# A change to a kernel

A Trainium2 kernel in raw Bass. Each change is traced through the code before it is run; then its result is given, and at the end why.

## The inputs

From the reference program:

~~~python
D_MODEL = 1024
BATCH = 1
SEQ = 1024
DEPTH = 1
MIX_WIDTH = D_MODEL
CONV_WIDTH = MIX_WIDTH // 2
CONV_GROUPS = 8
CONV_K = 3
RET_WIDTH = MIX_WIDTH - CONV_WIDTH
RET_HEADS = 4
RET_HEAD_DIM = RET_WIDTH // RET_HEADS
RET_CHUNK = 128
ROPE_BASE = 10000.0
D_FF = 4 * D_MODEL
NORM_EPS = 1e-6
IN_COLS = 3 * CONV_WIDTH + 4 * RET_WIDTH
DEPTH_2 = 2
N_MIXERS = 2
CONV_K_2 = 4
EPS = 1e-6
M_INNER = 2 * D_MODEL
M_HEADS = 4
M_DV = M_INNER // M_HEADS
M_DK = M_DV // 2
M_CHUNK = 64
R_WIDTH = 3 * D_MODEL // 2
R_BLOCKS = 8
R_BS = R_WIDTH // R_BLOCKS
LRU_C = 8.0
N_A = (DEPTH_2 + 1) // 2
N_B = DEPTH_2 // 2
_drawn_inputs = setup_inputs
def setup_inputs(seed=0):
    out = dict(first_inputs(seed))
    for name, value in second_inputs(seed + 1).items():
        if name != "x":
            out[name + "_2"] = value
    return out
def setup_inputs(seed=0):
    import zlib
    import numpy as np
    out = dict(_drawn_inputs(seed))
    spreads = {}
    factors = {'m_b_i_2': 64.0,
     'm_skip_2': 3.599,
     'r_b_a_2': 39.77,
     'r_b_x_2': 23.819,
     'm_norm_w_2': 3.074}
    for name, (base, spread) in spreads.items():
        noise = np.random.default_rng([zlib.crc32(name.encode()), seed]).standard_normal(out[name].shape)
        drawn = base * np.exp(spread * noise) if base else spread * noise
        out[name] = __import__('jax').numpy.asarray(drawn.astype(out[name].dtype))
    for name, factor in factors.items():
        out[name] = (out[name] * factor).astype(out[name].dtype)
    return out
~~~

## The kernel

This version passes the check below. Parts that the changes do not touch are left out, as marked.

~~~python
from contextlib import ExitStack
import concourse.bass as bass
from concourse import mybir
F32 = mybir.dt.float32
F32R = mybir.dt.float32r
ACT = mybir.ActivationFunctionType
ALU = mybir.AluOpType
ds = bass.ds
P = 128
D = 1024
S = 1024
KT = D // P
HALF = 512
EPS = 1e-6
# ... lines 15 to 21 stand in the diff
M_HEADS = 4
M_INNER = 2048
MT = M_INNER // P
# ... lines 25 to 28 left out
ROWS = M_HEADS * NCH
R_WIDTH = 1536
R_TILES = R_WIDTH // P
# ... lines 32 to 54 left out
    at, out = 0, {}
# ... lines 56 to 59 left out
UNIT0, UNITS = first_of(2)
PROJ0, _ = first_of(3)
AUX0, _ = first_of(4)
UNITS_OF = {row[0]: row[2] for row in PHASES}
PROJ_OF = {row[0]: row[3] for row in PHASES}
# ... lines 65 to 71 stand in the diff
       ("lam", R_TILES)]
VEC_AT = {}
# ... lines 74 to 85 left out
def from1(n):
    return n + 1
def from16(n):
    return n + 16
def build(nc, d):
    ctx = ExitStack()
    with ctx:
# ... lines 93 to 95 left out
        def sem(name):
            by_name[name] = ctx.enter_context(nc.semaphore(name))
            return by_name[name]
# ... lines 99 to 114 left out
        def place(name, shape, dt=F32, at=None):
            size = 4
            for n in shape[1:]:
                size *= n
            size = (size + 31) // 32 * 32
            where = top[0] if at is None else at
            t = nc.alloc_sbuf_tensor_at(name, list(shape), dt, offset=where)
            assert where + size <= end, (name, where + size - end)
            if at is None:
                top[0] += size
            return t, where + size
        def keep(name, shape, dt=F32):
# ... lines 127 to 133 left out
        ident = keep("ident", [P, P])
        identr = keep("identr", [P, P], F32R)
        ones = keep("ones", [P, P])
        eps = keep("eps", [P, 1])
        zero = keep("zero", [P, 1])
        onesr = keep("onesr", [P, 4], F32R)
# ... lines 140 to 144 left out
        def v(name, k=0, n=1):
            return vec[:, ds(VEC_AT[name] + k, n)]
        Ap = keep("tile_a", [P, 8 + S])
        A = Ap[:, 8:8 + S]
        B = keep("tile_b", [P, S])
        C = keep("tile_c", [P, S])
        Dt = keep("tile_d", [P, S])
        U_AT = top[0]
        Uh = keep("u_hi", [P, KT, S], F32R)
        Ul = keep("u_lo", [P, KT, S], F32R)
        V_AT = top[0]
# ... lines 156 to 158 left out
        def area(at, limit):
            cur = [at]
            def put(name, shape, dt=F32):
                t, cur[0] = place(name, shape, dt, at=cur[0])
# ... lines 163 to 168 stand in the diff
        QXh, QXl = put("qx_hi", [P, S], F32R), put("qx_lo", [P, S], F32R)
        Kth, Ktl = put("kt_hi", [P, S], F32R), put("kt_lo", [P, S], F32R)
# ... lines 171 to 178 left out
        Cp = put("conv_in", [P, 8 + S])
        put = area(V_AT, end)
        E = put("inner_e", [P, S])
# ... lines 182 to 202 left out
        cols = put("cols", [P, 5, ROWS])
        hc = put("head_cols", [P, 6, NCH])
        dlb = put("dlb", [P, ROWS])
        num = put("m_num", [P, DV])
        dcol = put("m_dcol", [P, 8])
# ... lines 208 to 241 left out
        Z3 = place("lru_z", [P, RT, S], F32, at=V_AT)[0]
        I3 = place("lru_i", [P, RT, S], F32, at=V_AT + 4 * RT * S)[0]
        PJ = ctx.enter_context(nc.psum_tensor("proj", [P, 2, 1024], F32))
# ... lines 245 to 250 stand in the diff
        w_used = [sem("w_used0"), sem("w_used1")]
        pj_full = [sem("pj_full0"), sem("pj_full1")]
# ... lines 253 to 262 stand in the diff
        rstd_ready = sem("rstd_ready")
        y_ready = sem("y_ready")
        u_rounded = sem("u_rounded")
# ... lines 266 to 268 left out
        x_scaled = sem("x_scaled")
        def use(phase, i, k):
            return slot_uses(UNIT0[phase], UNITS_OF[phase], i, k)
        def tile(phase, i, k):
            return slot_uses(PROJ0[phase], PROJ_OF[phase], i, k)
# ... lines 274 to 280 stand in the diff
        PE_SUMS = {p: (1, 3, 5, 7) if p in ("norm1", "norm4") else (7,) for p in NORMS}
        def sums_before(phase, t, by_pe):
            n = 0
            for p in NORMS:
                for u in range(1, 7):
                    if p == phase and u >= t:
                        return n
                    n += (u in PE_SUMS[p]) == by_pe
                if p == phase:
                    return n
        GREADY = dict(ret=1, conv=5, ffn=9, lru=41)
        block = ctx.enter_context(nc.Block())
        w_in = d["w_in"].rearrange("(t p) n -> p t n", p=P)
        w_out = d["w_out"].rearrange("(t p) n -> p t n", p=P)
        w_up = d["w_up"].rearrange("(t p) n -> p t n", p=P)
# ... lines 296 to 302 left out
        r_out = d["r_w_out"].rearrange("(t p) n -> p t n", p=P)
        def sems(names):
# ... lines 305 to 328 stand in the diff
                dst = raw[:, k % 2, :].rearrange("p (t n) -> p t n", n=width)[:, 0:src.shape[1], 0:src.shape[2]]
                sp.dma_start(dst, src).then_inc(w_loaded[k % 2], 16)
# ... lines 331 to 375 left out
            def head(i, last):
# ... lines 377 to 389 left out
                for k in range(2, 4):
                    load("mlstm", i, 4 + k, m_out[:, ds(i * VT, VT), k * 256:(k + 1) * 256], 256)
# ... lines 392 to 400 stand in the diff
            with sp.Fori(0, R_PAIRS) as i:
# ... lines 402 to 405 left out
                    load("lru", i, k, w[ds(i, 1), :, :].rearrange("a p (t n) -> (a p) t n", n=P), P)
# ... lines 407 to 417 stand in the diff
            pool.wait_ge(consts_r, 4)
            def split_unit(s, n):
                pool.wait_ge(w_loaded[s], 16 * n + 16)
                pool.wait_ge(w_used[s], n + 1)
                nc.gpsimd.tensor_tensor(wh[:, s, :], raw[:, s, :], zero[:, 0:1].broadcast_to([P, 1024]),
                                        ALU.add).then_inc(w_rounded, 1)
# ... lines 424 to 430 stand in the diff
                        pool.wait_ge(sq_ready, first + t + 1)
                        nc.gpsimd.tensor_tensor(C[:, :], C[:, :], (A, B)[t % 2][:, :], ALU.add) \
# ... lines 433 to 439 stand in the diff
                        nc.gpsimd.tensor_tensor(Ul[:, t, :], (A, B, C)[t % 3][:, :], Uh[:, t, :].bitcast(F32),
                                                ALU.subtract).then_inc(u_ready[1], 1)
            def split_units(first, after):
                with pool.Fori(0, (after - first) // 2 - 1) as i:
                    split_unit(1, i + first // 2)
                    split_unit(0, i + (first // 2 + 1))
                split_unit(1, after // 2 - 1)
            norm("norm1", 0)
            split_units(0, UNIT0["norm2"])
# ... lines 449 to 456 stand in the diff
                for hf in range(2):
                    tok = slice(hf * HALF, (hf + 1) * HALF)
                    pool.wait_ge(h["h_kt0hi"], 2 * i + (hf + 1))
# ... lines 460 to 490 left out
                    nc.gpsimd.tensor_tensor(I3[:, t, :], I3[:, t, :], A[:, :], ALU.mult).then_inc(l["l_ix"], 1)
# ... lines 492 to 506 left out
        def _(pe):
# ... lines 508 to 519 left out
            def start_aux(phase, i, k):
                pe.wait_ge(ax_free[k % 2], aux(phase, i, k))
# ... lines 522 to 540 left out
            def down(phase, i, k0, p0, gh, gl, kts, ready=None, closes_first=True):
                s = k0 % 2
                start_unit(phase, i, k0)
                for kt in range(kts):
                    if ready is not None:
                        pe.wait_ge(g_ready, ready + kt + 1)
                    for j in range(2):
                        if kt == 0:
                            start_tile(phase, i, p0 + j)
                        for h2 in range(2):
                            tok = slice(h2 * HALF, (h2 + 1) * HALF)
# ... lines 552 to 559 left out
            def down_rest(phase, i, k0, p0, gh, gl, kts):
                for k in range(1, 4):
# ... lines 562 to 568 stand in the diff
                own = PE_SUMS[phase]
                for t in own[:-1] + ("C",) + own[-1:]:
                    if t == "C":
                        pe.wait_ge(sq_added, sums_before(phase, 8, False))
                    else:
                        pe.wait_ge(sq_ready, first + t + 1)
# ... lines 575 to 594 stand in the diff
                up("ret", i, 1, 1)
                up("ret", i, 2, 2)
# ... lines 597 to 603 left out
                pe.wait_ge(pj_free[0], tile("ret", i, 2) + 1)
# ... lines 605 to 651 left out
            norm_sums("norm2")
            with pe.Fori(0, FF_BLOCKS) as i:
# ... lines 654 to 660 stand in the diff
            for k in range(2):
                start_unit("gate", 0, k)
                for q in range(4):
                    kt = 4 * k + q
                    pe.wait_ge(*u_wait("norm4")(kt))
                    for j in range(2):
# ... lines 667 to 673 stand in the diff
                for k in range(6):
                    up("inner", i, k, k)
# ... lines 676 to 687 left out
                    start_tile("mlstm", i, p)
# ... lines 689 to 721 left out
                    pe.wait_ge(pj_free[kk], tile("mlstm", i, 6 + kk) + 1)
# ... lines 723 to 739 left out
                    pe.wait_ge(pj_free[s], tile("mlstm", i, 6 + s) + 1)
# ... lines 741 to 809 left out
            with pe.Fori(0, R_PAIRS) as i:
# ... lines 811 to 814 left out
                for k in range(2):
                    s = k
                    start_unit("lru", i, 4 + k)
                    for t in range(RT):
# ... lines 819 to 821 left out
                        for q in qs:
                            for j in range(2):
                                tok = slice(j * HALF, (j + 1) * HALF)
# ... lines 825 to 828 left out
                        ins.then_inc(pj_full[p % 2], 1)
# ... lines 830 to 843 stand in the diff
            def fn(out, in_, func, scale=1.0, bias=0.0):
                return nc.scalar.activation(out, in_, func, bias=bias, scale=scale)
            def norm(phase):
                first = 8 * NORMS.index(phase)
                for t in range(KT):
                    if phase == "norm4":
                        act.wait_ge(x_scaled, t + 1)
                    elif phase == "norm1":
                        for s in range(2):
                            act.wait_ge(pj_free[s], tile("read", 0, 6) + 1)
                    else:
                        ph, i, p = SOURCE[phase]
                        act.wait_ge(pj_free[t % 2], tile(ph, i, p + t) + 1)
                    if t >= 3:
# ... lines 858 to 881 stand in the diff
                act.wait_ge(s, 4)
            with act.Fori(0, RET_HEADS) as i:
                for q in range(2):
                    act.wait_ge(pj_full[q], tile("ret", i, q) + 1)
# ... lines 886 to 896 left out
                act.wait_ge(pj_full[0], tile("ret", i, 2) + 1)
# ... lines 898 to 910 left out
                fn(A[:, :], AX[:, 0, :], ACT.Square).then_inc(ax_free[0], 1)
                act.wait_ge(pj_full[1], tile("ret", i, 3) + 1)
# ... lines 913 to 921 stand in the diff
                for cc in range(2):
                    p = 3 * cc
                    act.wait_ge(pj_full[p % 2], tile("conv", i, p) + 1)
                    act.wait_ge(c["c_n"], from1(2 * i + cc))
                    fn(B[:, :], PJ[:, p % 2, :], ACT.Copy).then_inc(pj_free[p % 2], 1)
                    p = 3 * cc + 2
# ... lines 928 to 936 stand in the diff
                        .then_inc(g_rounded, 1)
            norm("norm2")
# ... lines 939 to 954 left out
                act.wait_ge(pj_full[k], tile("gate", 0, k) + 1)
                fn(GR[:, k * HALF:(k + 1) * HALF], PJ[0:2 * M_HEADS, k, 0:HALF], ACT.Identity, 1.0, mbif[:, :]).then_inc(pj_free[k], 1)
            for k in range(2):
                act.wait_ge(pj_free[k], tile("gate", 0, k) + 1)
# ... lines 959 to 984 left out
            with act.Fori(0, MT // 2) as i:
                for jj in range(2):
# ... lines 987 to 989 left out
                    act.wait_ge(pj_full[s], tile("inner", i, p) + 1)
# ... lines 991 to 993 left out
                    act.wait_ge(pj_free[s], tile("inner", i, p) + 1)
# ... lines 995 to 1004 left out
                    act.wait_ge(pj_full[s], tile("inner", i, p + 1) + 1)
# ... lines 1006 to 1008 left out
                    act.wait_ge(pj_full[s], tile("inner", i, p + 2) + 1)
                    act.wait_ge(m["st_o"], from16(32 * i + 16 * jj))
                    fn(O[:, :], PJ[:, s, :], ACT.Sigmoid).then_inc(pj_free[s], 1)
                    act.wait_ge(pj_free[s], tile("inner", i, p + 2) + 1)
                    act.dma_start(o_kept[ds(j, 1), :, :].rearrange("a p s -> (a p) s"), O[:, :]) \
                        .then_inc(m["st_o"], 16)
                    act.wait_ge(m["m_zs"], from1(2 * i + (jj + 1)))
                    act.dma_start(zs_kept[ds(j, 1), :, :].rearrange("a p s -> (a p) s"), Q[:, :]) \
                        .then_inc(m["st_zs"], 16)
# ... lines 1018 to 1027 stand in the diff
            def head(i, last):
                act.wait_ge(pj_full[1], tile("mlstm", i, 0))
# ... lines 1030 to 1032 left out
                    act.wait_ge(pj_full[p % 2], tile("mlstm", i, p) + 1)
# ... lines 1034 to 1038 left out
                    act.wait_ge(pj_full[kk], tile("mlstm", i, 4 + kk) + 1)
# ... lines 1040 to 1043 left out
                    act.wait_ge(pj_full[kk], tile("mlstm", i, 6 + kk) + 1)
# ... lines 1045 to 1059 left out
                for step in range(NCH + 2):
# ... lines 1061 to 1075 left out
                    if step >= 2:
                        n = step - 2
                        act.wait_ge(h["h_y"], from1(NCH * i + (n + 1)))
                        fn(GXh[:, :, n * P:(n + 1) * P], yy[:, :].rearrange("p (t s) -> p t s", t=VT),
                           ACT.Copy).then_inc(h["h_yhi"], 1)
                if not last:
                    for u in range(4):
# ... lines 1083 to 1088 stand in the diff
            norm("norm5")
            with act.Fori(0, R_PAIRS) as i:
# ... lines 1091 to 1139 left out
        def _(dve):
            raise_starts(dve, "dve")
            V = nc.vector
            def tt(out, a, b, op=ALU.mult):
                return V.tensor_tensor(out, a, b, op)
            def stt(out, a, s, b, op0=ALU.mult, op1=ALU.add):
                return V.scalar_tensor_tensor(out=out, in0=a, scalar=s, in1=b, op0=op0, op1=op1)
# ... lines 1147 to 1152 stand in the diff
                    for t in range(KT):
                        stt(X[:, t, :], X[:, t, :], v(g, t), Dt[:, :], ALU.mult, ALU.mult).then_inc(x_scaled, 1)
                    return
                for t in range(KT):
                    if t >= 3:
                        dve.wait_ge(u_ready[(t - 3) % 2], UREADY[phase] // 2 + (t - 3) // 2 + 1)
                    stt((A, B, C)[t % 3][:, :], X[:, t, :], v(g, t), Dt[:, :], ALU.mult, ALU.mult) \
                        .then_inc(y_ready, 1)
                    if t % 2 == 1:
                        u = t - 1
                        dve.wait_ge(u_rounded, UREADY[phase] + u + 1)
                        lo(Ul[:, u, :], (A, B, C)[u % 3][:, :], Uh[:, u, :]).then_inc(u_ready[0], 1)
            def add_down_tile(phase, i, p0, t):
                s = (p0 + t) % 2
                dve.wait_ge(pj_full[s], tile(phase, i, p0 + t) + 1)
                tt(X[:, t, :], PJ[:, s, :], X[:, t, :], ALU.add).then_inc(pj_free[s], 1)
            def add_down(phase, i, p0):
                for t in range(KT):
# ... lines 1171 to 1183 stand in the diff
            with dve.Fori(0, RET_HEADS) as i:
                for q in range(2):
                    scale = 1.0 if q == 0 else float(P) ** -0.5
                    dve.wait_ge(pj_full[q], tile("ret", i, q) + 1)
# ... lines 1188 to 1190 left out
                    dve.wait_ge(pj_free[q], tile("ret", i, q) + 1)
# ... lines 1192 to 1216 left out
                for n in range(NCH - 1):
# ... lines 1218 to 1221 left out
                        ins.then_inc(r["r_state"], 1)
                    else:
# ... lines 1224 to 1229 stand in the diff
                dve.wait_ge(pj_free[1], tile("ret", i, 3) + 1)
                tt(C[:, :], C[:, :], Dt[:, :]).then_inc(r["r_y"], 1)
                dve.wait_ge(g_rounded, i + (GREADY["ret"] + 1))
# ... lines 1233 to 1240 left out
            with dve.Fori(0, 2) as i:
                for cc in range(2):
                    q = 2 * i + cc
                    p = 3 * cc + 1
                    dve.wait_ge(pj_full[p % 2], tile("conv", i, p) + 1)
# ... lines 1246 to 1260 stand in the diff
                    dve.wait_ge(g_rounded, 2 * i + (GREADY["conv"] + cc + 1))
                    tt(Gl[:, ds(q, 1), :].rearrange("p a s -> p (a s)"), Dt[:, :],
# ... lines 1263 to 1266 left out
            with dve.Fori(0, FF_BLOCKS) as i:
                for k in range(5):
                    if k < 4:
                        T = (A, B)[k % 2]
# ... lines 1271 to 1325 left out
            with dve.Fori(0, MT // 2) as i:
                for jj in range(2):
                    j = 2 * i + jj
                    p = 3 * jj
# ... lines 1330 to 1341 stand in the diff
                    dve.wait_ge(m["st_zs"], from16(32 * i + 16 * jj))
# ... lines 1343 to 1350 stand in the diff
                    .then_inc(h["h_xsplit"], 1)
            def head(i, last):
# ... lines 1353 to 1392 left out
                for step in range(NCH + 2):
# ... lines 1394 to 1402 left out
                    if 1 <= step <= NCH:
                        n = step - 1
                        g = NCH * i + n
                        dve.wait_ge(h["h_qc"], from1(g + 1))
                        V.tensor_scalar(dcol[:, 0:1], AX[:, 1, 0:1], hc[:, 2, n:n + 1], AX[:, 1, 2:3], ALU.mult,
# ... lines 1408 to 1424 stand in the diff
                        dve.wait_ge(h["h_hh"], from1(g + 1))
                        V.bn_stats(bst[:, 0:6], hh[:, :]).then_inc(h["h_st"], 1)
                        dve.wait_ge(h["h_st"], g + 1)
# ... lines 1428 to 1440 left out
                    if 1 <= step <= NCH:
# ... lines 1442 to 1445 left out
                        V.tensor_scalar(hh[:, :], hh[:, :], mst[:, 0:1], mst[:, 3:4], ALU.subtract, ALU.mult) \
                            .then_inc(h["h_hn"], 1)
                for t in range(KT):
# ... lines 1449 to 1456 stand in the diff
            norm("norm5")
            V.memset(Ap[:, 0:8], 0.0).then_inc(l["l_pad"], 1)
            dve.wait_ge(l["l_pad"], 1)
            with dve.Fori(0, R_PAIRS) as i:
                for t in range(RT):
                    j = 3 * i + t
# ... lines 1463 to 1474 stand in the diff
                def minus_rest(t):
                    dve.wait_ge(l["l_aa"], 3 * i + (t + 1))
                    stt(R3[:, t, :], R3[:, t, :], 1.0, Dt[:, :], ALU.add, ALU.mult).then_inc(l["l_e"], 1)
# ... lines 1478 to 1481 left out
                for t in range(RT):
# ... lines 1483 to 1493 left out
                    tt(B[:, :], Z3[:, t, :], R3[:, t, :]).then_inc(l["l_y"], 1)
                    if t < RT - 1:
# ... lines 1496 to 1508 stand in the diff
    from concourse.bass_utils import run_bass_kernel_spmd
    arrays = {k: np.asarray(v) for k, v in inputs.items()}
# ... lines 1511 to 1534 left out
    const = {
# ... lines 1536 to 1541 left out
        "xi": np.broadcast_to(xi[None], (P, RET_HEADS, P)),
        "negmask": np.where(diff >= 0, 0.0, -1e30),
# ... lines 1544 to 1550 stand in the diff
        "rba": arrays["r_b_a_2"][0], "rbx": arrays["r_b_x_2"][0], "lam": arrays["r_lam_2"][0],
    }
    packed = {k: columns(a) for k, a in vectors.items()}
    packed["zeta"] = zeta.T
# ... lines 1555 to 1561 stand in the diff
        "r_w_in": arrays["r_w_in_2"][0], "r_w_out": arrays["r_w_out_2"][0],
        "gate_a": gate_weight(arrays["r_w_a_2"][0]), "gate_x": gate_weight(arrays["r_w_x_2"][0]),
# ... lines 1564 to 1574 left out
~~~

## The check

Each version is built for the chip and then run in the instruction-level simulator with its race detector on. The run must end, and the outputs must be finite and agree with the reference within bounds. A version can fail by a data race, a semaphore race, a deadlock, NaN or inf, wrong values, a read of memory that it has not written, or a refusal by the build. The simulator fills memory that was never written with NaN and refuses most reads of bytes that still belong to an earlier tile.

## Change 1, to the kernel above

~~~diff
--- before.py
+++ after.py
@@ -15,7 +15,7 @@
 RET_HEADS = 4
 CONV_TILES = 4
 CHUNK = 128
-CONSTS = 9 * 16
+CONSTS = 8 * 16
 NCH = S // CHUNK
 RET_COL = 1536
 FF_BLOCKS = 8
@@ -65,7 +65,7 @@
 AUX_OF = {row[0]: row[4] for row in PHASES}
 def slot_uses(first, per, i, k):
     return first // 2 + (per // 2) * i + k // 2
-VEC = [("n1g", KT), ("n2g", KT), ("n3g", KT), ("n4g", KT), ("n5g", KT), ("n6g", KT),
+VEC = [("n1g", KT), ("n2g", KT), ("n3g", KT), ("n4g", KT), ("n5g", KT),
        ("cnw", 3 * CONV_TILES), ("cng", CONV_TILES), ("rng", RET_HEADS), ("zeta", RET_HEADS),
        ("chunk_decay", RET_HEADS), ("mcw", 4 * MT), ("mcb", MT), ("mnw", MT), ("msk", MT),
        ("rcw", 4 * R_TILES), ("rcb", R_TILES), ("rba", R_TILES), ("rbx", R_TILES),
@@ -163,6 +163,9 @@
                 assert cur[0] <= limit, (name, cur[0] - limit)
                 return t
             return put
+        XT = place("tokens", [P, S // P, D], F32, at=U_AT)[0]
+        gain6 = place("gain6", [P, D], F32, at=V_AT)[0]
+        rcol = place("rstd6", [P, 2, 2 * (S // P)], F32, at=V_AT + 4 * D)[0]
         put = area(X_AT, X_END)
         Qh, Ql = put("q_hi", [P, S], F32R), put("q_lo", [P, S], F32R)
         Kh, Kl = put("k_hi", [P, S], F32R), put("k_lo", [P, S], F32R)
@@ -245,6 +248,7 @@
         AX = ctx.enter_context(nc.psum_tensor("aux", [P, 2, 1024], F32))
         consts = sem("consts")
         consts_r = sem("consts_r")
+        ident_loaded = sem("ident_loaded")
         w_loaded = [sem("w_loaded0"), sem("w_loaded1")]
         w_rounded = sem("w_rounded")
         w_split = [sem("w_split0"), sem("w_split1")]
@@ -253,10 +257,13 @@
         pj_free = [sem("pj_free0"), sem("pj_free1")]
         ax_full = [sem("ax_full0"), sem("ax_full1")]
         ax_free = [sem("ax_free0"), sem("ax_free1")]
-        xt_loaded = [sem("xt_loaded0"), sem("xt_loaded1")]
+        xt_loaded = [sem("xt_loaded%d" % t) for t in range(4)]
         x_spilled = sem("x_spilled")
         x_back = [sem("x_back0"), sem("x_back1"), sem("x_back2")]
-        out_stored = [sem("out_stored0"), sem("out_stored1")]
+        out_stored = sem("out_stored")
+        gain6_loaded = sem("gain6_loaded")
+        r6_root = sem("r6_root")
+        r6_ready = sem("r6_ready")
         sq_ready = sem("sq_ready")
         sq_used = sem("sq_used")
         sq_added = sem("sq_added")
@@ -274,7 +281,7 @@
         def aux(phase, i, k):
             return slot_uses(AUX0[phase], AUX_OF[phase], i, k)
         NORMS = ["norm1", "norm2", "norm3", "norm4", "norm5", "norm6"]
-        GAINS = dict(norm1="n1g", norm2="n2g", norm3="n3g", norm4="n4g", norm5="n5g", norm6="n6g")
+        GAINS = dict(norm1="n1g", norm2="n2g", norm3="n3g", norm4="n4g", norm5="n5g")
         SOURCE = dict(norm1=("read", 0, 0), norm2=("conv_down", 0, 0), norm3=("ffn", FF_BLOCKS - 1, 4),
                       norm5=("mlstm", M_HEADS - 1, 8), norm6=("lru", R_PAIRS - 1, 12))
         UREADY = dict(norm1=0, norm2=8, norm4=16, norm5=24)
@@ -305,24 +312,23 @@
             return {n: sem(n) for n in names.split()}
         r = sems("r_swapped r_sin r_rotated r_qhi r_qlo r_qx r_qxhi r_qxlo r_khi r_klo "
                  "r_kthi r_vthi r_smhi r_smlo r_state r_shi r_slo r_rstd r_y1 r_y")
-        c = sems("c_pad c_0 c_1 c_2 c_sq c_rstd c_n")
+        c = sems("c_pad c_taps c_sq c_rstd c_n")
         f_sq = sem("f_sq")
-        m = sems("m_pad m_c0 m_c1 m_c2 m_conv m_xc m_zn m_zs st_xm st_xc st_zn st_zs st_o "
+        m = sems("m_pad m_taps m_conv m_xc m_zn m_zs st_xm st_xc st_zn st_zs st_o "
                  "g_stored g_back ga_exp ga_abs ga_step ga_last ga_lastback ga_m ga_mback ga_rows ga_exps "
                  "ga_dl lam_abs lam_exp")
         h = sems("h_x0 h_x1 h_xround h_xsplit h_vhi h_qhi h_khi h_hc h_diag h_w "
                  "h_smhi h_smlo h_c h_chi h_clo0 h_clo1 h_den h_och h_znc h_zsc "
-                 "h_s0 h_sw h_kt0hi h_kt1hi h_kt0lo h_kt1lo h_qc h_sv h_cu h_t1 h_num h_d0 h_d1 h_d2 h_oT h_hh h_st h_st2 h_std h_rs h_hn h_hnT "
+                 "h_s0 h_sw h_kt0hi h_kt1hi h_kt0lo h_kt1lo h_qc h_sv h_cu h_t1 h_num h_dsteps h_oT h_hh h_st h_st2 h_std h_rs h_hn h_hnT "
                  "h_y1 h_y h_yhi h_done")
-        l = sems("l_pad l_c0 l_c1 l_c2 l_xc l_xchi l_xclo l_a l_th l_aa l_e l_sqrt l_x l_ix l_bt "
+        l = sems("l_pad l_taps l_xc l_xchi l_xclo l_a l_th l_aa l_e l_sqrt l_x l_ix l_bt "
                  "l_h l_y")
         @block.sync
         def _(sp):
-            for t in range(8):
-                if t >= 2:
-                    sp.wait_ge(pj_full[t % 2], t // 2)
-                sp.dma_start((B, C)[t % 2][:, :], d["x"][t * P:(t + 1) * P, :]) \
-                    .then_inc(xt_loaded[t % 2], 16)
+            for q in range(4):
+                sp.dma_start(XT[:, 2 * q:2 * q + 2, :],
+                             d["x"][2 * q * P:(2 * q + 2) * P, :].rearrange("(t p) n -> p t n", p=P)) \
+                    .then_inc(xt_loaded[q], 16)
             def load(phase, i, k, src, width):
                 n = use(phase, i, k)
                 sp.wait_ge(w_split[k % 2], from1(n))
@@ -392,9 +398,12 @@
                 if not last:
                     sp.wait_ge(h["h_done"], from1(NCH * i + NCH))
                     stage_x(i + 1, xm_kept, 0)
-            for name in ("st_xm", "st_xc", "st_zn", "st_zs", "st_o"):
+            for name in ("st_xm", "st_zn"):
                 sp.wait_ge(m[name], from16(16 * MT))
+            sp.wait_ge(m["m_conv"], from1(MT))
             stage_x(0, xm_kept, 0)
+            for name in ("st_xc", "st_zs", "st_o"):
+                sp.wait_ge(m[name], from16(16 * MT))
             with sp.Fori(0, M_HEADS - 1) as i:
                 head(i, False)
             head(M_HEADS - 1, True)
@@ -407,11 +416,12 @@
                 for k in range(1, 3):
                     load("lru", i, 5 + k, r_in[:, :, ds(i * 384 + (R_WIDTH + k * P), P)], P)
                 load_down("lru", i, 8, r_out, i * RT, RT)
+            sp.wait_ge(pj_full[1], tile("write", 0, 0))
+            sp.dma_start(gain6[:, :], d["gain6"]).then_inc(gain6_loaded, 16)
             for t in range(8):
                 sp.wait_ge(pj_free[t % 2], tile("write", 0, t) + 1)
-                sp.dma_start(d["out"][t * P:(t + 1) * P, :], (B, C)[t % 2][:, :]).then_inc(out_stored[t % 2], 16)
-            for s in out_stored:
-                sp.wait_ge(s, 64)
+                sp.dma_start(d["out"][t * P:(t + 1) * P, :], XT[:, t, :]).then_inc(out_stored, 16)
+            sp.wait_ge(out_stored, 16 * 8)
         @block.gpsimd
         def _(pool):
             raise_starts(pool, "pool")
@@ -424,7 +434,7 @@
                 pool.wait_ge(w_rounded, 2 * n + (s + 1))
                 nc.gpsimd.tensor_tensor(wl[:, s, :], raw[:, s, :], wh[:, s, :].bitcast(F32),
                                         ALU.subtract).then_inc(w_split[s], 1)
-            def norm(phase, unit=None):
+            def norm(phase, unit=None, count=1):
                 first = 8 * NORMS.index(phase)
                 for t in range(1, 7):
                     if t not in PE_SUMS[phase]:
@@ -433,7 +443,8 @@
                             .then_inc(sq_added, 1)
                         pool.wait_ge(sq_added, sums_before(phase, t + 1, False))
                 if unit is not None:
-                    split_unit(0, unit // 2)
+                    for s in range(count):
+                        split_unit(s, unit // 2)
                 if phase in UREADY:
                     for t in range(1, KT, 2):
                         pool.wait_ge(u_rounded, UREADY[phase] + t + 1)
@@ -449,8 +460,10 @@
             norm("norm2", UNIT0["ffn"])
             split_units(UNIT0["ffn"], UNIT0["norm3"])
             norm("norm3")
-            norm("norm4", UNIT0["gate"])
-            split_units(UNIT0["gate"], UNIT0["mlstm"])
+            norm("norm4", UNIT0["gate"], 2)
+            with pool.Fori(UNIT0["inner"] // 2, UNIT0["mlstm"] // 2) as i:
+                for s in range(2):
+                    split_unit(s, i)
             with pool.Fori(0, M_HEADS) as i:
                 for k in range(6):
                     split_unit(k % 2, use("mlstm", i, k))
@@ -562,7 +575,7 @@
                     start_unit(phase, i, k0 + k)
                     for j in range(2):
                         project(phase, i, k0 + k, p0 + 2 * k + j, gh, gl, kts, 256, j * P, closes=j == 0)
-            def norm_sums(phase):
+            def norm_sums(phase, closes=False):
                 first = 8 * NORMS.index(phase)
                 for j in range(2):
                     start_aux(phase, 0, j)
@@ -575,20 +588,23 @@
                     for j in range(2):
                         ins = mm(AX[:, j, 0:HALF], ones[:, :], (C if t == "C" else B)[:, j * HALF:(j + 1) * HALF],
                                  start=t == (own[:-1] + ("C",))[0], stop=t == 7)
+                        if closes and t == (own[:-1] + ("C",))[0] and j == 0:
+                            ins.then_inc(w_used[1], 1)
                         if t == 7:
                             ins.then_inc(ax_full[j], 1)
                         elif j == 1 and t != "C":
                             ins.then_inc(sq_used, 1)
             u_wait = lambda phase: (lambda kt: (u_ready[kt % 2], UREADY[phase] // 2 + kt // 2 + 1))
-            pe.wait_ge(consts, CONSTS)
-            pe.wait_ge(consts_r, 4)
+            pe.wait_ge(ident_loaded, 16)
             for t in range(8):
-                pe.wait_ge(xt_loaded[t % 2], 16 * (t // 2 + 1))
+                pe.wait_ge(xt_loaded[t // 2], 16)
                 start_tile("read", 0, t)
                 for kt in range(KT):
                     ins = nc.tensor.transpose(PJ[:, t % 2, kt * P:(kt + 1) * P],
-                                              (B, C)[t % 2][:, kt * P:(kt + 1) * P], ident[:, :])
+                                              XT[:, t, kt * P:(kt + 1) * P], ident[:, :])
                 ins.then_inc(pj_full[t % 2], 1)
+            pe.wait_ge(consts, CONSTS)
+            pe.wait_ge(consts_r, 4)
             norm_sums("norm1")
             with pe.Fori(0, RET_HEADS) as i:
                 up("ret", i, 0, 0, u_wait("norm1"))
@@ -654,7 +670,7 @@
                 for k in range(4):
                     up("ffn", i, k, k, u_wait("norm2") if k == 0 else None)
                 down("ffn", i, 4, 4, Gh, Gl, 4, GREADY["ffn"] + 4 * i)
-            norm_sums("norm3")
+            norm_sums("norm3", closes=True)
             norm_sums("norm4")
             for j in range(2):
                 start_tile("gate", 0, j)
@@ -667,7 +683,7 @@
                         tok = slice(j * HALF, (j + 1) * HALF)
                         ins = mm3(PJ[:, j, 0:HALF], wh[:, k, q * P:(q + 1) * P], wl[:, k, q * P:(q + 1) * P],
                                   Uh[:, kt, tok], Ul[:, kt, tok], kt == 0, kt == KT - 1,
-                                  1 - k if q == 0 and j == 0 else None)
+                                  0 if k == 1 and q == 0 and j == 0 else None)
                         if kt == KT - 1:
                             ins.then_inc(pj_full[j], 1)
             with pe.Fori(0, MT // 2) as i:
@@ -830,14 +846,24 @@
                 for k in range(1, 3):
                     up("lru", i, 5 + k, 9 + k)
                 down("lru", i, 8, 12, G3h, G3l, RT, GREADY["lru"] + 3 * i)
-            norm_sums("norm6")
-            pe.wait_ge(x_scaled, 16)
-            for t in range(8):
+            def turn(t):
                 start_tile("write", 0, t)
                 for kt in range(KT):
                     ins = nc.tensor.transpose(PJ[:, t % 2, kt * P:(kt + 1) * P], X[:, kt, t * P:(t + 1) * P],
                                               ident[:, :])
                 ins.then_inc(pj_full[t % 2], 1)
+            for t in range(2):
+                turn(t)
+            start_aux("norm6", 0, 0)
+            pe.wait_ge(sq_added, sums_before("norm6", 8, False))
+            pe.wait_ge(sq_ready, 8 * NORMS.index("norm6") + 8)
+            for t in range(8):
+                tok = slice(t * P, (t + 1) * P)
+                mm(AX[:, 0, 2 * t:2 * t + 2], C[:, tok], ones[:, 0:2], start=True, stop=False)
+                ins = mm(AX[:, 0, 2 * t:2 * t + 2], B[:, tok], ones[:, 0:2], start=False, stop=True)
+            ins.then_inc(ax_full[0], 1)
+            for t in range(2, 8):
+                turn(t)
         @block.scalar
         def _(act):
             raise_starts(act, "act")
@@ -858,24 +884,29 @@
                         by_pe = t - 2 in PE_SUMS[phase]
                         act.wait_ge(sq_used if by_pe else sq_added, sums_before(phase, t - 1, by_pe))
                     fn((A, B)[t % 2][:, :] if t else C[:, :], X[:, t, :], ACT.Square).then_inc(sq_ready, 1)
+                if phase == "norm6":
+                    act.wait_ge(ax_full[0], aux(phase, 0, 0) + 1)
+                    act.wait_ge(pj_full[1], tile("write", 0, 0))
+                    fn(rcol[:, 0, :], AX[:, 0, 0:2 * (S // P)], ACT.Sqrt, 1.0 / D, eps[:, 0:1]) \
+                        .then_inc(r6_root, 1)
+                    return
                 for j in range(2):
                     at = slice(j * HALF, (j + 1) * HALF)
                     act.wait_ge(ax_full[j], aux(phase, 0, j) + 1)
-                    fn(C[:, at], AX[:, j, 0:HALF], ACT.Ln, 1.0 / D, eps[:, 0:1]).then_inc(ax_free[j], 1)
-                    act.wait_ge(ax_free[j], aux(phase, 0, j) + 1)
-                    fn(Dt[:, at], C[:, at], ACT.Exp, -0.5).then_inc(rstd_ready, 1)
+                    fn(C[:, at], AX[:, j, 0:HALF], ACT.Sqrt, 1.0 / D, eps[:, 0:1]).then_inc(ax_free[j], 1)
                 if phase in UREADY:
                     for t in range(KT):
                         act.wait_ge(y_ready, UREADY[phase] + t + 1)
                         fn(Uh[:, t, :], (A, B, C)[t % 3][:, :], ACT.Copy).then_inc(u_rounded, 1)
             for dst, name in ((ident, "ident"), (ones, "ones"), (group64, "group64"), (vec, "vec"),
                               (mbif, "mbif"), (cos, "cos"), (sin, "sin"), (decay, "decay"), (xi, "xi")):
-                act.dma_start(dst[tuple(slice(None) for _ in dst.shape)], d[name]).then_inc(consts, 16)
-            act.wait_ge(consts, CONSTS)
-            act.wait_ge(consts_r, 4)
+                act.dma_start(dst[tuple(slice(None) for _ in dst.shape)], d[name]) \
+                    .then_inc(ident_loaded if name == "ident" else consts, 16)
             for s in range(2):
                 act.wait_ge(pj_free[s], tile("read", 0, 6) + 1)
             act.dma_start(x_kept, X[:, :, :]).then_inc(x_spilled, 16)
+            act.wait_ge(consts, CONSTS)
+            act.wait_ge(consts_r, 4)
             norm("norm1")
             act.wait_ge(x_spilled, 16)
             for s in u_ready:
@@ -913,9 +944,7 @@
                 fn(Dt[:, :], PJ[:, 1, :], ACT.Silu).then_inc(pj_free[1], 1)
                 act.wait_ge(ax_full[1], aux("ret", i, 5) + 1)
                 act.wait_ge(r["r_slo"], i + 1)
-                fn(B[:, :], AX[:, 1, :], ACT.Ln, 1.0 / P, eps[:, 0:1]).then_inc(ax_free[1], 1)
-                act.wait_ge(ax_free[1], aux("ret", i, 5) + 1)
-                fn(B[:, :], B[:, :], ACT.Exp, -0.5).then_inc(r["r_rstd"], 1)
+                fn(B[:, :], AX[:, 1, :], ACT.Sqrt, 1.0 / P, eps[:, 0:1]).then_inc(ax_free[1], 1)
                 act.wait_ge(r["r_y"], i + 1)
                 fn(Gh[:, ds(i, 1), :].rearrange("p a s -> p (a s)"), C[:, :], ACT.Copy).then_inc(g_rounded, 1)
             with act.Fori(0, 2) as i:
@@ -928,9 +957,7 @@
                     act.wait_ge(pj_free[p % 2], tile("conv", i, p) + 1)
                     fn(B[:, :], Dt[:, :], ACT.Square).then_inc(c["c_sq"], 1)
                     act.wait_ge(ax_full[cc], aux("conv", i, cc) + 1)
-                    fn(B[:, :], AX[:, cc, :], ACT.Ln, 1.0 / 64, eps[:, 0:1]).then_inc(ax_free[cc], 1)
-                    act.wait_ge(ax_free[cc], aux("conv", i, cc) + 1)
-                    fn(B[:, :], B[:, :], ACT.Exp, -0.5).then_inc(c["c_rstd"], 1)
+                    fn(B[:, :], AX[:, cc, :], ACT.Sqrt, 1.0 / 64, eps[:, 0:1]).then_inc(ax_free[cc], 1)
                     act.wait_ge(pj_full[1], tile("conv", i, 0))
                     act.wait_ge(c["c_n"], from1(2 * i + (cc + 1)))
                     fn(Gh[:, ds(2 * i + cc, 1), :].rearrange("p a s -> p (a s)"), Dt[:, :], ACT.Copy) \
@@ -1018,10 +1045,6 @@
                     act.wait_ge(m["m_zn"], from1(2 * i + (jj + 1)))
                     act.dma_start(zn_kept[ds(j, 1), :, :].rearrange("a p s -> (a p) s"), B[:, :]) \
                         .then_inc(m["st_zn"], 16)
-            act.wait_ge(ax_full[0], aux("gate", 0, 0) + 1)
-            fn(cols[:, :, :].rearrange("p q r -> p (q r)"), AX[:, 0, 0:5 * ROWS], ACT.Copy).then_inc(ax_free[0], 1)
-            act.wait_ge(ax_full[1], aux("gate", 0, 1) + 1)
-            fn(dlb[:, :], AX[:, 1, 0:ROWS], ACT.Copy).then_inc(ax_free[1], 1)
             def stage(i, u):
                 act.wait_ge(h["h_x%d" % (u % 2)], 64 * i + 16 * (u // 2 + 1))
                 fn((XMh, GXh)[u // VT][:, u % VT, :], (A, B)[u % 2][:, :], ACT.Copy).then_inc(h["h_xround"], 1)
@@ -1083,6 +1106,10 @@
                         stage(i + 1, u)
             for u in range(4):
                 stage(0, u)
+            act.wait_ge(ax_full[0], aux("gate", 0, 0) + 1)
+            fn(cols[:, :, :].rearrange("p q r -> p (q r)"), AX[:, 0, 0:5 * ROWS], ACT.Copy).then_inc(ax_free[0], 1)
+            act.wait_ge(ax_full[1], aux("gate", 0, 1) + 1)
+            fn(dlb[:, :], AX[:, 1, 0:ROWS], ACT.Copy).then_inc(ax_free[1], 1)
             with act.Fori(0, M_HEADS - 1) as i:
                 head(i, False)
             head(M_HEADS - 1, True)
@@ -1147,6 +1174,10 @@
             def lo(out, whole, hi):
                 return V.tensor_tensor(out, whole, hi.bitcast(F32), ALU.subtract)
             def norm(phase):
+                for j in range(2):
+                    at = slice(j * HALF, (j + 1) * HALF)
+                    dve.wait_ge(ax_free[j], aux(phase, 0, j) + 1)
+                    V.reciprocal(Dt[:, at], C[:, at]).then_inc(rstd_ready, 1)
                 dve.wait_ge(rstd_ready, 2 * NORMS.index(phase) + 2)
                 g = GAINS[phase]
                 if phase not in UREADY:
@@ -1171,13 +1202,14 @@
                     add_down_tile(phase, i, p0, t)
             V.memset(eps[:, :], EPS).then_inc(consts_r, 1)
             V.memset(zero[:, :], 0.0).then_inc(consts_r, 1)
-            dve.wait_ge(consts, CONSTS)
+            dve.wait_ge(ident_loaded, 16)
             V.tensor_copy(identr[:, :], ident[:, :]).then_inc(consts_r, 1)
-            V.tensor_copy(onesr[:, :], ones[:, 0:4]).then_inc(consts_r, 1)
             for t in range(8):
                 dve.wait_ge(pj_full[t % 2], tile("read", 0, t) + 1)
                 V.tensor_copy(X[:, :, t * P:(t + 1) * P], PJ[:, t % 2, :].rearrange("p (k s) -> p k s", k=KT)) \
                     .then_inc(pj_free[t % 2], 1)
+            dve.wait_ge(consts, CONSTS)
+            V.tensor_copy(onesr[:, :], ones[:, 0:4]).then_inc(consts_r, 1)
             norm("norm1")
             dve.wait_ge(x_spilled, 16)
             by_chunk = lambda a: a[:, :].rearrange("p (n s) -> p n s", n=NCH)
@@ -1224,6 +1256,8 @@
                         ins.then_inc(ax_free[1], 1)
                 dve.wait_ge(r["r_shi"], i + 1)
                 lo(Kl[:, :], B[:, :], Kh[:, :]).then_inc(r["r_slo"], 1)
+                dve.wait_ge(ax_free[1], aux("ret", i, 5) + 1)
+                V.reciprocal(B[:, :], B[:, :]).then_inc(r["r_rstd"], 1)
                 dve.wait_ge(r["r_rstd"], i + 1)
                 stt(C[:, :], C[:, :], v("rng", i), B[:, :], ALU.mult, ALU.mult).then_inc(r["r_y1"], 1)
                 dve.wait_ge(r["r_y1"], i + 1)
@@ -1246,15 +1280,17 @@
                     dve.wait_ge(pj_free[(p - 1) % 2], tile("conv", i, p - 1) + 1)
                     tt(Cp[:, 8:8 + S], PJ[:, p % 2, :], B[:, :]).then_inc(pj_free[p % 2], 1)
                     dve.wait_ge(pj_free[p % 2], tile("conv", i, p) + 1)
-                    V.tensor_scalar(Dt[:, :], Cp[:, 6:6 + S], v("cnw", q), None, ALU.mult).then_inc(c["c_0"], 1)
-                    dve.wait_ge(c["c_0"], 2 * i + (cc + 1))
-                    stt(Dt[:, :], Cp[:, 7:7 + S], v("cnw", CONV_TILES + q), Dt[:, :]).then_inc(c["c_1"], 1)
-                    dve.wait_ge(c["c_1"], 2 * i + (cc + 1))
-                    stt(Dt[:, :], Cp[:, 8:8 + S], v("cnw", 2 * CONV_TILES + q), Dt[:, :]).then_inc(c["c_2"], 1)
-                    dve.wait_ge(c["c_2"], 2 * i + (cc + 1))
+                    V.tensor_scalar(Dt[:, :], Cp[:, 6:6 + S], v("cnw", q), None, ALU.mult).then_inc(c["c_taps"], 1)
+                    dve.wait_ge(c["c_taps"], 6 * i + (3 * cc + 1))
+                    stt(Dt[:, :], Cp[:, 7:7 + S], v("cnw", CONV_TILES + q), Dt[:, :]).then_inc(c["c_taps"], 1)
+                    dve.wait_ge(c["c_taps"], 6 * i + (3 * cc + 2))
+                    stt(Dt[:, :], Cp[:, 8:8 + S], v("cnw", 2 * CONV_TILES + q), Dt[:, :]).then_inc(c["c_taps"], 1)
+                    dve.wait_ge(c["c_taps"], 6 * i + (3 * cc + 3))
                     p = 3 * cc + 2
                     dve.wait_ge(pj_full[p % 2], tile("conv", i, p) + 1)
                     tt(Dt[:, :], PJ[:, p % 2, :], Dt[:, :]).then_inc(pj_free[p % 2], 1)
+                    dve.wait_ge(ax_free[cc], aux("conv", i, cc) + 1)
+                    V.reciprocal(B[:, :], B[:, :]).then_inc(c["c_rstd"], 1)
                     dve.wait_ge(c["c_rstd"], 2 * i + (cc + 1))
                     dve.wait_ge(pj_free[p % 2], tile("conv", i, p) + 1)
                     stt(Dt[:, :], Dt[:, :], v("cng", q), B[:, :], ALU.mult, ALU.mult).then_inc(c["c_n"], 1)
@@ -1330,12 +1366,12 @@
                     dve.wait_ge(pj_free[p % 2], tile("inner", i, p) + 1)
                     dve.wait_ge(m["m_xc"], from1(2 * i + jj))
                     V.tensor_scalar(E[:, :], Ap[:, 5:5 + S], v("mcw", j), v("mcb", j), ALU.mult, ALU.add) \
-                        .then_inc(m["m_c0"], 1)
-                    dve.wait_ge(m["m_c0"], 2 * i + (jj + 1))
-                    stt(E[:, :], Ap[:, 6:6 + S], v("mcw", MT + j), E[:, :]).then_inc(m["m_c1"], 1)
-                    dve.wait_ge(m["m_c1"], 2 * i + (jj + 1))
-                    stt(E[:, :], Ap[:, 7:7 + S], v("mcw", 2 * MT + j), E[:, :]).then_inc(m["m_c2"], 1)
-                    dve.wait_ge(m["m_c2"], 2 * i + (jj + 1))
+                        .then_inc(m["m_taps"], 1)
+                    dve.wait_ge(m["m_taps"], 6 * i + (3 * jj + 1))
+                    stt(E[:, :], Ap[:, 6:6 + S], v("mcw", MT + j), E[:, :]).then_inc(m["m_taps"], 1)
+                    dve.wait_ge(m["m_taps"], 6 * i + (3 * jj + 2))
+                    stt(E[:, :], Ap[:, 7:7 + S], v("mcw", 2 * MT + j), E[:, :]).then_inc(m["m_taps"], 1)
+                    dve.wait_ge(m["m_taps"], 6 * i + (3 * jj + 3))
                     stt(E[:, :], Ap[:, 8:8 + S], v("mcw", 3 * MT + j), E[:, :]).then_inc(m["m_conv"], 1)
                     dve.wait_ge(pj_free[(p + 1) % 2], tile("inner", i, p + 1) + 1)
                     dve.wait_ge(m["m_xc"], from1(2 * i + (jj + 1)))
@@ -1343,8 +1379,6 @@
                     stt(Q[:, :], Fx[:, :], v("msk", j), H[:, :], ALU.mult, ALU.mult).then_inc(m["m_zs"], 1)
                     dve.wait_ge(m["st_zn"], from16(32 * i + 16 * jj))
                     V.tensor_scalar(B[:, :], H[:, :], v("mnw", j), None, ALU.mult).then_inc(m["m_zn"], 1)
-            for s in range(2):
-                dve.wait_ge(ax_free[s], aux("gate", 0, s) + 1)
             def stage(i, u):
                 dve.wait_ge(h["h_xround"], 8 * i + (u + 1))
                 lo((XMl, GXl)[u // VT][:, u % VT, :], (A, B)[u % 2][:, :], (XMh, GXh)[u // VT][:, u % VT, :]) \
@@ -1408,17 +1442,17 @@
                                         ALU.add).then_inc(h["h_den"], 1)
                         dve.wait_ge(h["h_den"], from1(g + 1))
                         V.tensor_scalar(dcol[:, 3:4], dcol[:, 0:1], -1.0, hc[:, 3, n:n + 1], ALU.mult,
-                                        ALU.max).then_inc(h["h_d0"], 1)
+                                        ALU.max).then_inc(h["h_dsteps"], 1)
                         dve.wait_ge(h["h_t1"], from1(g + 1))
                         dve.wait_ge(h["h_sv"], g + 1)
                         tt(num[:, :], PJ[:, 0, DV:2 * DV], t1[:, :], ALU.add).then_inc(h["h_num"], 1)
-                        dve.wait_ge(h["h_d0"], g + 1)
-                        tt(dcol[:, 1:2], dcol[:, 0:1], dcol[:, 3:4], ALU.max).then_inc(h["h_d1"], 1)
-                        dve.wait_ge(h["h_d1"], g + 1)
-                        V.reciprocal(dcol[:, 2:3], dcol[:, 1:2]).then_inc(h["h_d2"], 1)
+                        dve.wait_ge(h["h_dsteps"], 3 * g + 1)
+                        tt(dcol[:, 1:2], dcol[:, 0:1], dcol[:, 3:4], ALU.max).then_inc(h["h_dsteps"], 1)
+                        dve.wait_ge(h["h_dsteps"], 3 * g + 2)
+                        V.reciprocal(dcol[:, 2:3], dcol[:, 1:2]).then_inc(h["h_dsteps"], 1)
                         dve.wait_ge(h["h_oT"], from1(g + 1))
                         dve.wait_ge(h["h_num"], from1(g + 1))
-                        dve.wait_ge(h["h_d2"], g + 1)
+                        dve.wait_ge(h["h_dsteps"], 3 * g + 3)
                         dve.wait_ge(h["h_hnT"], from1(g))
                         stt(hh[:, :], num[:, :], dcol[:, 2:3], PJ[:, 1, 0:DV], ALU.mult, ALU.mult) \
                             .then_inc(h["h_hh"], 1)
@@ -1449,8 +1483,12 @@
                     add_down_tile("mlstm", i, 8, t)
                     if t % 2 == 0 and not last:
                         stage(i + 1, t // 2)
+            for name in ("st_xc", "st_zs", "st_o"):
+                dve.wait_ge(m[name], from16(16 * MT))
             for u in range(4):
                 stage(0, u)
+            for s in range(2):
+                dve.wait_ge(ax_free[s], aux("gate", 0, s) + 1)
             with dve.Fori(0, M_HEADS - 1) as i:
                 head(i, False)
             head(M_HEADS - 1, True)
@@ -1463,12 +1501,12 @@
                     dve.wait_ge(pj_free[t % 2], tile("lru", i, t) + 1)
                     dve.wait_ge(l["l_xclo"], from1(3 * i + t))
                     V.tensor_scalar(B[:, :], Ap[:, 5:5 + S], v("rcw", j), v("rcb", j), ALU.mult, ALU.add) \
-                        .then_inc(l["l_c0"], 1)
-                    dve.wait_ge(l["l_c0"], 3 * i + (t + 1))
-                    stt(B[:, :], Ap[:, 6:6 + S], v("rcw", R_TILES + j), B[:, :]).then_inc(l["l_c1"], 1)
-                    dve.wait_ge(l["l_c1"], 3 * i + (t + 1))
-                    stt(B[:, :], Ap[:, 7:7 + S], v("rcw", 2 * R_TILES + j), B[:, :]).then_inc(l["l_c2"], 1)
-                    dve.wait_ge(l["l_c2"], 3 * i + (t + 1))
+                        .then_inc(l["l_taps"], 1)
+                    dve.wait_ge(l["l_taps"], 9 * i + (3 * t + 1))
+                    stt(B[:, :], Ap[:, 6:6 + S], v("rcw", R_TILES + j), B[:, :]).then_inc(l["l_taps"], 1)
+                    dve.wait_ge(l["l_taps"], 9 * i + (3 * t + 2))
+                    stt(B[:, :], Ap[:, 7:7 + S], v("rcw", 2 * R_TILES + j), B[:, :]).then_inc(l["l_taps"], 1)
+                    dve.wait_ge(l["l_taps"], 9 * i + (3 * t + 3))
                     stt(B[:, :], Ap[:, 8:8 + S], v("rcw", 3 * R_TILES + j), B[:, :]).then_inc(l["l_xc"], 1)
                     dve.wait_ge(l["l_xchi"], 3 * i + (t + 1))
                     lo(XCl[:, t, :], B[:, :], XCh[:, t, :]).then_inc(l["l_xclo"], 1)
@@ -1496,13 +1534,14 @@
                         minus_rest(t + 1)
                     low(t)
                 add_down("lru", i, 12)
-            norm("norm6")
+            dve.wait_ge(r6_root, 1)
+            V.reciprocal(rcol[:, 1, :], rcol[:, 0, :]).then_inc(r6_ready, 1)
+            dve.wait_ge(r6_ready, 1)
+            dve.wait_ge(gain6_loaded, 16)
             for t in range(8):
-                T = (B, C)[t % 2]
                 dve.wait_ge(pj_full[t % 2], tile("write", 0, t) + 1)
-                if t >= 2:
-                    dve.wait_ge(out_stored[t % 2], 16 * (t // 2))
-                V.tensor_copy(T[:, :], PJ[:, t % 2, :]).then_inc(pj_free[t % 2], 1)
+                stt(XT[:, t, :], PJ[:, t % 2, :], rcol[:, 1, 2 * t:2 * t + 1], gain6[:, :], ALU.mult, ALU.mult) \
+                    .then_inc(pj_free[t % 2], 1)
 def kernel(**inputs):
     import numpy as np
     import concourse.bacc as bacc
@@ -1544,7 +1583,7 @@
     }
     vectors = {
         "n1g": arrays["norm1_g"], "n2g": arrays["norm2_g"], "n3g": arrays["final_norm_g"],
-        "n4g": arrays["ln_g_2"][0], "n5g": arrays["ln_g_2"][1], "n6g": arrays["final_g_2"],
+        "n4g": arrays["ln_g_2"][0], "n5g": arrays["ln_g_2"][1],
         "cnw": arrays["conv_w"], "cng": arrays["conv_norm_g"], "rng": arrays["ret_norm_g"],
         "mcw": arrays["m_conv_w_2"][0], "mcb": arrays["m_conv_b_2"][0], "mnw": arrays["m_norm_w_2"][0],
         "msk": arrays["m_skip_2"][0], "rcw": arrays["r_conv_w_2"][0], "rcb": arrays["r_conv_b_2"][0],
@@ -1555,7 +1594,7 @@
     packed["chunk_decay"] = np.broadcast_to(np.exp(log_gamma * CHUNK)[None], (P, RET_HEADS))
     feeds = {k: np.ascontiguousarray(a, dtype=f32) for k, a in const.items()}
     feeds |= {
-        "x": arrays["x"][0], "w_in": arrays["w_in"], "w_out": arrays["w_out"], "w_up": arrays["w_up"],
+        "x": arrays["x"][0], "gain6": np.broadcast_to(arrays["final_g_2"], (P, D)), "w_in": arrays["w_in"], "w_out": arrays["w_out"], "w_up": arrays["w_up"],
         "w_down": arrays["w_down"], "m_w_in": arrays["m_w_in_2"][0],
         "m_w_q": arrays["m_w_q_2"][0].reshape(M_INNER, DK), "m_w_k": arrays["m_w_k_2"][0].reshape(M_INNER, DK),
         "m_w_v": arrays["m_w_v_2"][0].reshape(M_INNER, DV), "m_w_out": arrays["m_w_out_2"][0],
~~~

### Trace

1. The diff, hunk by hunk.
- `CONSTS` becomes 8*16; `ident` gets its own semaphore `ident_loaded`; `n6g` leaves `VEC`.
- New overlays: `XT` (32 KiB at `U_AT`), `gain6` (4 KiB at `V_AT`), `rcol` (128 bytes at `V_AT + 4096`).
- Four `xt_loaded`; one `out_stored`; new `gain6_loaded`, `r6_root`, `r6_ready`; merged tap semaphores.
- SP: four token loads into `XT`; the wait before `stage_x(0)` is split; `gain6` load; stores come from `XT`.
- Pool: `norm` may split two units; the loop after norm4 changes.
- PE: `norm_sums(closes)`, gate closing, read transposes from `XT`, `turn(t)`, per-token sums for norm6.
- ACT: Ln/Exp becomes Sqrt; norm6 writes `rcol`; the `cols`/`dlb` copies move.
- DVE: reciprocals; the tap waits; the `ax_free` gate wait moves; final `stt` into `XT`; `norm("norm6")` is removed.

2. Constants. Eight DMAs remain on `consts`, giving 128 = `CONSTS`. `consts_r` still receives four: `eps`, `zero`, `identr`, `onesr`. PE transposes need `ident` only and wait `ident_loaded` 16. DVE waits the same before `identr`, and `consts` before `onesr`. Pool's `consts_r` 4 arrives after the eight reads, which depend on SP's token loads and PE, not on Pool. No cycle.

3. `XT` at start. Each load q fills tiles 2q and 2q+1; PE waits `xt_loaded[t // 2]` 16, one DMA per semaphore, so 16 means all landed. `XT` is exactly the bytes of `Uh` (8*1024*4 = 32768). The first `Uh` write in norm1 follows `y_ready`, which follows DVE's reads of all `pj_full`, which follow the transposes. Ordered.

4. Merged taps. Conv: three increments per `cc`, six per i; waits 6i+3cc+1, +2, +3. At i=1, cc=1: 10, 11, 12. Mixer: the same with `jj`. LRU: nine per i; at i=1, t=2: 16, 17, 18. All are raised and waited on by DVE, each raise after the preceding wait, so each value has one meaning. `h_dsteps`: 3g+1, 3g+2, 3g+3, with only the `num` add between, which does not raise it. Sound.

5. Rstd split. ACT writes `C[:, at]` and raises `ax_free[j]`; DVE waits `aux+1`, reads `C`, writes `Dt`, raises `rstd_ready`; two per phase for phases 1 to 5 satisfies `2 * index + 2`. In ret, ACT writes `B` after `r_slo`, DVE waits `ax_free[1]`, then inverts in place and waits `r_rstd`. In conv DVE waits `ax_free[cc]` and ACT rewrites `B` only after `c_n`. The Trainium skill (VectorE page) says the pipeline drain does not make a same-engine read-after-write safe; here each has its semaphore.

6. Weight slots. Gate formerly closed slot 1 at k=0 and slot 0 at k=1. Now norm3's first matmul (`"C"`, j=0) raises `w_used[1]`, and k=1 raises `w_used[0]`. The totals match. Pool's norm4 splits units s=0 and 1, then ascending pairs from inner; order agrees with `w_rounded` at 2n+s+1. The slot-1 wait is met by norm3, before gate, so Pool cannot block on a matmul that waits for `Ul`. Closed.

7. Staging. SP loads tokens after `st_xm`, `st_zn` and `m_conv`; DVE waits `st_xc`, `st_zs`, `st_o` before its stage. ACT's stage writes `XMh` without those three waits; whether `XMh` shares bytes with the stored tiles stands in left-out placement lines, so it is not decided here.

8. Norm6 sums. Each t writes columns 2t, 2t+1 of `AX[:, 0]`, 16 columns, in one bank. Each `start=True` clears bits, not data, and earlier groups have already closed with `stop=True`, so nothing is lost. Output is 128 tokens by 2, legal for fp32. ACT reads 16 columns after `ax_full[0]`; DVE waits `r6_root`, then `r6_ready`.

9. `gain6` and `rcol` lie inside the 12 KiB `Z3`. SP waits `pj_full[1]` at `tile("write", 0, 0)`, meaning the last odd lru tile (19) is full. That down projection needed G for t=0..2, made after the reads of `Z3`. ACT's `rcol` write has the same wait. The final `stt` has one PSUM input, and `Uh`'s last PE reads precede `pj_full` for write 0. Ordered.

10. `turn(0)`: who has written X before it reads? The removed lines are `pe.wait_ge(x_scaled, 16)` and `norm_sums("norm6")`, which waited for squares of all eight X tiles. `turn(0)` now comes right after the lru loop: `start_tile("write", 0, 0)`, then transposes of `X[:, kt, 0:128]` for kt=0..7.

The last writers of X are DVE's `add_down("lru", i, 12)`: tile t uses slot (12+t)%2 and raises `pj_free[s]`. Tiles 0, 2, 4, 6 raise `pj_free[0]`; tiles 1, 3, 5, 7 raise `pj_free[1]`.

11. Does `start_tile` cover tile 7? Its body is left out, but its sibling prints as `pe.wait_ge(ax_free[k % 2], aux(phase, i, k))`, one slot, and its callers start slots one at a time (gate calls it for each j). So write tile 0 waits `pj_free[0]` at the count of even tiles, reached when X tile 6 is added. DVE runs in order, so tiles 0 to 6 are done. Tile 7 is issued next and signals `pj_free[1]`, which PE waits on only in `turn(1)`.

12. Could something else order it? PE's own earlier `pj_full` for tile 19 lets the add start; it does not say that it ended. The `sq_ready` and `sq_added` waits come after both early turns. So PE's kt=7 transpose reads `X[:, 7, 0:128]` while DVE's `tt(X[:, 7, :], ...)` may be writing it. Engines are ordered only by semaphores, as the Trainium skill's architecture page states. The read and the write have no ordering between them.

13. Weighing. The taps, reciprocals, weight slots and overlays close. `turn(0)` against the add of X tile 7 has no wait on the printed lines, on every schedule; a detector would report it even where the timing happens to give right values. Stale values would be the milder consequence, met later. The forecast is a data race on X between PE and DVE.

Verdict before the run: it fails with a data race (chance of passing: 8 in 100).

### Result

The version failed with a data race.

~~~text
RaceCondition: Single-core race (core 0)
WRITE(x_res_49) without proper synchronization with prior op READ(x_res_49) which is PE instruction #12742, but this WRITE is only synchronized with PE instructions through #12734.
Prior Instruction I-5226 :  PE Matmult out=[dt.float32@proj_set+896:[[2048, 128], [1, 128]]] in=[dt.float32@ident_53_set:[[128, 128], [1, 128]], dt.float32@x_res_49_set+7168:[[8192, 128], [1, 128]]] start_tensor_calc=True stop_tensor_calc=True is_transpose=True tile_size=(128, 128) tile_position=(0, 0)  update:S[pj_full0]++1
Current Instruction I-8269 : DVE TensorTensor wait:S[pj_full1]>=R[DVE_tmp_8264] out=[dt.float32@x_res_49_set+7168:[[8192, 128], [1, 1024]]] in=[dt.float32@proj_set+1024:[[2048, 128], [1, 1024]], dt.float32@x_res_49_set+7168:[[8192, 128], [1, 1024]]] op=AluOpType.add  update:S[pj_free1]++1
~~~

## Trying a fix

Steps 10 to 12 found this fault. The prior read is PE's kt=7 transpose in `turn(0)` (`x_res_49_set+7168`, `proj_set+896`); the current write is DVE's add of X tile 7, which raises `pj_free1`. PE must wait for that count before `turn(0)`.

~~~diff
--- before.py
+++ after.py
@@ -853,4 +853,5 @@
                                               ident[:, :])
                 ins.then_inc(pj_full[t % 2], 1)
+            pe.wait_ge(pj_free[1], tile("write", 0, 1))
             for t in range(2):
                 turn(t)
~~~

`tile("write", 0, 1)` is the number of earlier uses of slot 1, so `pj_free[1]` reaches it when DVE has added X tile 7. `start_tile` likely covers slot 0 and tile 6 in the same way. Those adds wait only for `pj_full` values already raised by PE, so no cycle arises and no count changes. The remaining risk is a fault in the final scaling, in the `gain6` and `rcol` overlays or in the values, none of which the stopped run confirmed. Chance of passing: 87 in 100.

The patched version passed the check.

The run confirms that one wait on `pj_free[1]` before `turn(0)` clears the race and that no further fault shows in this check; the patched version was not run on a chip. The patch cures the fault. It gives up `turn(0)` overlapping the add of X tile 7, an overlap that was the race only in the kt=7 transpose. That `start_tile` covers slot 0 and tile 6 rests on left-out lines, as the forecast says.

## Why change 1 failed

The rule is that engines are ordered only by semaphores, and the Trainium skill's architecture page calls unsynced access to the same memory a real hazard. Before the change, `pe.wait_ge(x_scaled, 16)` and the sums of `norm_sums("norm6")`, which waited for squares of all of `X`, stood ahead of the first transpose. On a chip, PE could transpose tile 7 without its last addend. No chip run is shown.

The trace in hindsight. The forecast was right, and by the true cause: steps 10 to 12 decided it. Step 11 leaned on the left-out body of `start_tile`, inferred from `start_aux`; the message, in which the transpose ran before the DVE add of tile 7 that raises `pj_free1`, settles that slot 1 was not waited on there.

Step 7 misnames the loads: `stage_x(0, xm_kept, 0)` takes `xm_kept`, not the tokens. Its doubt about the staging writes stays open in the printed lines, though the patched version passed the check with them unchanged.

To carry over. When a consumer is moved ahead of a wait that covered a whole buffer, check that the waits left cover every tile it reads, including the tile whose completion is signalled on the other slot's semaphore.
